# A change to a kernel

A Trainium2 kernel in Tile for eight cores. Each change is traced through the code before it is run; then its result is given, and at the end why.

## The inputs

From the reference program:

~~~python
D_MODEL = 2048
BATCH = 1
SEQ = 512
DEPTH = 2
N_META = 16
BLOCK = 128
PAD_FRONT = BLOCK - N_META
REAL_START = BLOCK
RMS_EPS = 1e-6
NEG_INF = -1e30
LOG_FLOOR = 1e-30
HA = 4
DK_A = 128
DV_A = 128
A_WIDTH = HA * DV_A
CHUNK_A = 16
HB = 16
KVH_B = 2
DH_B = 64
B_WIDTH = HB * DH_B
WINDOW = 128
ROPE_THETA = 10000.0
POOL_WINDOWS = (2, 4, 8, 16)
NG_C = 4
CG_C = 128
C_WIDTH = NG_C * CG_C
MIX_WIDTH = A_WIDTH + B_WIDTH + C_WIDTH
IN_SIZES = (HA * DK_A, HA * DK_A, A_WIDTH, A_WIDTH,
            B_WIDTH, KVH_B * DH_B, KVH_B * DH_B, B_WIDTH,
            C_WIDTH, C_WIDTH)
IN_COLS = sum(IN_SIZES)
kernel_name = "hymba_hgrn2_swa_pool_hybrid"
_drawn_inputs = setup_float32
def setup_float32(seed: int = 0) -> dict:
    key = jax.random.key(0)
    ks = jax.random.split(key, 12)
    f32 = jnp.float32
    return {
        "x": jax.random.normal(ks[0], (BATCH, SEQ, D_MODEL), f32),
        "meta_tokens": jax.random.normal(ks[1], (N_META, D_MODEL), f32),
        "lb_logits": 0.5 * jax.random.normal(ks[2], (DEPTH, HA * DK_A), f32),
        "norm_g": 1.0 + 0.02 * jax.random.normal(ks[3], (DEPTH, D_MODEL), f32),
        "w_in": jax.random.normal(ks[4], (DEPTH, D_MODEL, IN_COLS), f32) * D_MODEL ** -0.5,
        "q_norm_g": 1.0 + 0.02 * jax.random.normal(ks[5], (DEPTH, DH_B), f32),
        "k_norm_g": 1.0 + 0.02 * jax.random.normal(ks[6], (DEPTH, DH_B), f32),
        "attn_sinks": 0.5 * jax.random.normal(ks[7], (DEPTH, HB), f32),
        "hgrn_norm_g": 1.0 + 0.02 * jax.random.normal(ks[8], (DEPTH, DV_A), f32),
        "pool_w": jax.random.normal(ks[9], (DEPTH, NG_C, CG_C, CG_C), f32) * CG_C ** -0.5,
        "pool_scale": 1.0 + 0.02 * jax.random.normal(ks[10], (DEPTH, C_WIDTH), f32),
        "w_out": jax.random.normal(ks[11], (DEPTH, MIX_WIDTH, D_MODEL), f32) * MIX_WIDTH ** -0.5,
    }
def setup_float32(seed=0):
    import zlib
    import numpy as np
    out = dict(_drawn_inputs(seed))
    spreads = {}
    factors = {'lb_logits': 3.598,
     'norm_g': 3.665,
     'q_norm_g': 8.0,
     'k_norm_g': 8.0,
     'attn_sinks': 8.0,
     'hgrn_norm_g': 7.446,
     'pool_scale': 8.0}
    for name, (base, spread) in spreads.items():
        noise = np.random.default_rng([zlib.crc32(name.encode()), seed]).standard_normal(out[name].shape)
        drawn = base * np.exp(spread * noise) if base else spread * noise
        out[name] = __import__('jax').numpy.asarray(drawn.astype(out[name].dtype))
    for name, factor in factors.items():
        out[name] = (out[name] * factor).astype(out[name].dtype)
    return out
def setup_inputs():
    return {k: jnp.asarray(v).astype(jnp.bfloat16) for k, v in setup_float32(0).items()}
~~~

## The kernel

This version passes the check below. Parts that the changes do not touch are left out, as marked.

~~~python
import ml_dtypes
import numpy as np
import concourse.bass as bass
from concourse import mybir
BF = mybir.dt.bfloat16
F32 = mybir.dt.float32
ACT = mybir.ActivationFunctionType
OP = mybir.AluOpType
D = 2048
NM = 16
NT = 528
TS = [272, 256]
T0 = [0, 272]
EPS = 1e-6
FLOOR = 1e-30
NEG = -1e30
ORD = {mybir.EngineType.PE, mybir.EngineType.DVE, mybir.EngineType.Activation}
WINDOWS = (2, 4, 8, 16)
def input_shard_spec():
    return {"w_out": (None, None, ("core_a", "core_b", "hbm"))}
def _constants():
    bf = ml_dtypes.bfloat16
# ... lines 23 to 53 left out
    for g, w in enumerate(WINDOWS):
# ... lines 55 to 58 left out
        dm = d[:16, :16]
        cnt = np.minimum(np.arange(16) + 1, w)[None, :]
        band[g, :16, 384:400] = ((dm >= 0) & (dm < w)) / cnt - (dm == 0)
    c["band"] = band.astype(bf)
    return c
def kernel(tc, ins, outs):
    nc = tc.nc
    V, S, PE, G = nc.vector, nc.scalar, nc.tensor, nc.gpsimd
# ... lines 67 to 71 left out
    P = pool_cm.__enter__()
    inl_cache = {}
    def inl(name):
        if name not in inl_cache:
            inl_cache[name] = nc.inline_tensor(np.ascontiguousarray(cst[name]), name="c_" + name)
        return inl_cache[name]
    def ptile(shape, dt, name):
        return P.tile(shape, dt, name=name)
# ... lines 80 to 83 left out
    def flat(t):
        return t[:].rearrange("p a b -> p (a b)")
# ... lines 86 to 88 left out
    TC = [34, 32]
# ... lines 90 to 118 left out
    def xprep(cc):
        with tc.psum_pool(name="xp", bufs=1) as XP:
            pw_ = XP.tile([128, 512], F32, name="pw0")
            def warmup(n):
                for _ in range(n):
                    PE.matmul(pw_[:], lhsT=ones_b[:], rhs=warm[:], start=True, stop=True)
            ow = flat(win[1][0])
            own = [ow[:, 0:544].rearrange("p (k t) -> p k t", k=16), ow[:, 544:1056].rearrange("p (k t) -> p k t", k=16)]
# ... lines 127 to 134 left out
            psg = XP.tile([128, 32], BF, name="psg")
# ... lines 136 to 145 left out
            for k0, nk in grp:
                pt = XP.tile([128, nk, 66], F32, name=f"pxt{k0}")
                pts.append(pt)
                for k in range(nk):
                    PE.matmul(pt[:, k, :], lhsT=xrow[:, (k0 + k) * 128:(k0 + k + 1) * 128], rhs=dg[:], start=True, stop=True)
            warmup(8)
            for h in range(2):
# ... lines 153 to 162 left out
    def arm(role, cc):
# ... lines 164 to 176 left out
        def load_w(l, j, hf=None):
            o = 0
            ks = slice(0, 16) if hf is None else slice(8 * hf, 8 * hf + 8)
            for c, n in cols[j]:
                nc.sync.dma_start(out=win[l][j][:, ks, o:o + n], in_=w_r[l][:, ks, bass.ds(c, n)])
                o += n
        with tc.sbuf_pool(name="arm" + role, bufs=1) as A1, \
                tc.sbuf_pool(name="wk" + role, bufs=2) as W2, \
                tc.psum_pool(name="pj" + role, bufs=2) as PJ, \
                tc.psum_pool(name="pb" + role, bufs=2) as PB:
            ld = nc.sync.dma_start
            la = nc.scalar.dma_start
            co = pid * 256
            gsr = A1.tile([2, 128], BF, name="gsr")
            sinkb = A1.tile([128, 2, nh], BF, name="sinkb")
            h_lo = r * 4 if isA else r * 4 + 1
            load_w(0, 0)
            load_w(0, 1, 0)
            load_w(0, 1, 1)
            if not isA:
                la(out=rotb[:], in_=inl("rot")[:])
                la(out=bones[:], in_=inl("bones")[:])
                la(out=rows[0:2, 0:64], in_=ins["k_norm_g"][:, :])
                la(out=rows[0:2, 64:128], in_=ins["q_norm_g"][:, :])
                la(out=rows[2:4, 0:64], in_=ins["q_norm_g"][:, :])
                la(out=rows[2:4, 64:128], in_=ins["q_norm_g"][:, :])
                la(out=rows[4:6, :], in_=ins["pool_scale"][:, bass.ds(r * 128, 128)])
                ld(out=sinT[:], in_=inl("sin")[:])
                ld(out=cosT[:], in_=inl("cos")[:])
            load_w(0, 2)
            if isA:
                lvl = A1.tile([128, 8, 128], BF, name="lvl")
                ld(out=lvl[:], in_=inl("lvl").rearrange("p (n i) -> p n i", n=8))
            def smalls(la):
                for l in range(2):
                    la(out=sinkb[:, l, :], in_=ins["attn_sinks"][l:l + 1, bass.ds(h_lo, nh)].to_broadcast([128, nh]))
                la(out=gsr[:], in_=ins["norm_g"][1:2, bass.ds(co, 256)].rearrange("a (c p) -> (a c) p", p=128))
            if not isA:
                smalls(la)
                ld(out=amask[:], in_=inl("amask")[:])
            load_w(0, 3)
            if isA:
                pass
            else:
                band = A1.tile([128, 400], BF, name="band")
                pw = A1.tile([128, 2, 128], BF, name="pw")
                bd = inl("band")
                ld(out=band[:], in_=bd[bass.ds(r, 1)].rearrange("a p f -> p (a f)"))
                for l in range(2):
                    ld(out=pw[:, l, :], in_=ins["pool_w"][l, bass.ds(r, 1)].rearrange("a c d -> c (a d)"))
            load_w(0, 4)
            load_w(0, 5)
            if isA:
                ld(out=rows[0:2, :], in_=ins["lb_logits"][:, bass.ds(r * 128, 128)])
                ld(out=rows[2:4, :], in_=ins["hgrn_norm_g"][:, :])
                ld(out=rows[4:6, 0:64], in_=ins["q_norm_g"][:, :])
                ld(out=rows[4:6, 64:128], in_=ins["k_norm_g"][:, :])
                smalls(ld)
                ld(out=rotb[:], in_=inl("rot")[:])
                ld(out=bones[:], in_=inl("bones")[:])
                ld(out=amask[:], in_=inl("amask")[:])
                ld(out=sinT[:], in_=inl("sin")[:])
                ld(out=cosT[:], in_=inl("cos")[:])
            ld(out=xo[:], in_=ins["x"][0].rearrange("(b p) d -> p b d", p=128)[:, :, bass.ds(co, 256)])
            ld(out=xom[:], in_=ins["meta_tokens"][:, bass.ds(co, 256)])
            ld(out=wout[0][:], in_=ins["w_out"][0].rearrange("(k p) c -> p k c", p=128))
            prm = A1.tile([128, 6], F32, name="prm")
            def params():
                psr = PB.tile([128, 6], BF, name="psr", tag="mi")
                PE.transpose(psr[:], rows[:], ident[0:6, 0:6])
                V.tensor_copy(prm[:], psr[:])
            nsink = A1.tile([128, 2, nh], F32, name="nsink")
            psink = A1.tile([128, 2, nh], F32, name="psink")
            lb = A1.tile([128, 8], F32, name="lb") if isA else None
            gqs = [4] if isA else [0, 2]
            rotg = [[A1.tile([128, 128], BF, name=f"rotg{l}{t}") for t in range(len(gqs))] for l in range(2)]
            gsel = A1.tile([128, 2], F32, name="gsel")
            def setup2():
                params()
                for l in range(2):
                    for t, c in enumerate(gqs):
                        V.tensor_scalar(out=rotg[l][t][:], in0=rotb[:], scalar1=prm[:, c + l:c + l + 1], scalar2=None, op0=OP.mult)
                V.tensor_scalar(out=nsink[:], in0=sinkb[:], scalar1=-1.0, scalar2=None, op0=OP.mult)
                V.tensor_copy(psink[:], sinkb[:])
                if isA:
                    V.tensor_tensor(out=lb[:, 0:1], in0=prm[:, 0:1], in1=prm[:, 1:2], op=OP.max)
                    V.tensor_scalar(out=lb[:, 1:3], in0=prm[:, 0:2], scalar1=lb[:, 0:1], scalar2=None, op0=OP.subtract)
                    S.activation(out=lb[:, 1:3], in_=lb[:, 1:3], func=ACT.Exp)
                    V.tensor_tensor(out=lb[:, 0:1], in0=lb[:, 1:2], in1=lb[:, 2:3], op=OP.add)
                    V.reciprocal(out=lb[:, 0:1], in_=lb[:, 0:1])
                    V.tensor_tensor(out=lb[:, 3:4], in0=lb[:, 2:3], in1=lb[:, 0:1], op=OP.mult)
                    V.tensor_scalar(out=lb[:, 4:5], in0=lb[:, 3:4], scalar1=-1.0, scalar2=1.0, op0=OP.mult, op1=OP.add)
                    V.tensor_scalar(out=lb[:, 5:6], in0=lb[:, 3:4], scalar1=-1.0, scalar2=None, op0=OP.add)
                    V.tensor_scalar(out=lb[:, 6:7], in0=lb[:, 3:4], scalar1=-1.0, scalar2=FLOOR, op0=OP.mult, op1=OP.add)
            def setup3():
                pg = PB.tile([128, 2], BF, name="pg", tag="mi")
                PE.transpose(pg[:], gsr[:], ident[0:2, 0:2])
                V.tensor_copy(gsel[:], pg[:])
            hasLo = True
            hasHi = not isA
            kz, vz = [], []
            for l in range(2):
                kz.append([None, None])
                vz.append([None, None])
                for s in range(2):
                    if (s == 1 and not hasHi):
                        continue
                    kt = A1.tile([128, NT], BF, name=f"kz{l}{s}")
                    vt = A1.tile([128, 5, 128], BF, name=f"vz{l}{s}")
                    G.memset(kt[64 * (1 - s):64 * (1 - s) + 64, :], 0.0)
                    G.memset(vt[:], 0.0)
                    kz[l][s] = kt
                    vz[l][s] = vt
            NPB = 4 if isA else 9
            pbuf = [A1.tile([128, 384], BF, name=f"pbuf{i}") for i in range(NPB)]
            for t in pbuf:
                G.memset(t[:], 0.0)
            pcnt = [0]
            rs = [None, [A1.tile([128, TS[h]], F32, name=f"rs1{h}") for h in range(2)]]
            def hown(h):
                blocks = [(xom[:, :], 16, 0), (xo[:, 0, :], 128, 16), (xo[:, 1, :], 128, 144)] if h == 0 else \
                    [(xo[:, 2, :], 128, 0), (xo[:, 3, :], 128, 128)]
                for c in range(2):
                    pt = PB.tile([128, TS[h]], BF, name="pxo", tag="mi")
                    for t, n, o in blocks:
                        PE.transpose(pt[:, o:o + n], t[:, c * 128:(c + 1) * 128], ident[0:n, 0:n])
                    S.activation(out=h0[h][:, c, :], in_=pt[:], func=ACT.Copy)
            def rs1(h):
                prs = PB.tile([128, TS[h]], F32, name="prs1", tag="big")
                PE.matmul(prs[:], lhsT=ones_f[0:8, :], rhs=rss[h][:], start=True, stop=True)
                S.activation(out=rs[1][h][:], in_=prs[:], func=ACT.Ln, scale=1.0 / D, bias=epsb[:])
                S.activation(out=rs[1][h][:], in_=rs[1][h][:], func=ACT.Exp, scale=-0.5)
            def idle(cnt, n=256):
                if cnt > 0:
                    pwm = PJ.tile([128, 512], F32, name="pwm", tag="pj")
                    for _ in range(cnt):
                        PE.matmul(pwm[:, 0:n], lhsT=ones_b[:], rhs=warm[:, 0:n], start=True, stop=True)
            class Fill:
                def __init__(self):
                    self.q = []
                    self.credit = 0.0
                def add(self, *gs):
                    self.q += gs
                def step(self):
                    while self.q:
                        try:
                            return next(self.q[0])
                        except StopIteration:
                            self.q.pop(0)
                    return None
                def pull(self, us):
                    self.credit = min(self.credit, 0.0) + us
                    while self.credit > 0:
                        c = self.step()
                        if c is None:
                            idle(int(min(self.credit, 1.2) * 0.6 / 0.12))
                            break
                        self.credit -= c
                def until(self, key):
                    while key not in done:
                        assert self.step() is not None, key
                def run(self, g):
                    for c in g:
                        if c:
                            self.pull(c)
                def drain(self):
                    while self.step() is not None:
                        pass
            fill = Fill()
            done = set()
            def proj(l, h, j, dst):
                T = TS[h]
                ps = PJ.tile([128, TS[h]], F32, name="pj", tag="pj")
                order = list(range(16)) if l == 0 else list(range(0, 16, 2)) + list(range(1, 16, 2))
                for i, k in enumerate(order):
                    src = xv[h][:, :, k, :] if l == 0 else hT1[h][:, k, :]
                    PE.matmul(ps[:], lhsT=win[l][j][:, k, :], rhs=src, start=(i == 0), stop=(i == 15))
                    if i < 15:
                        yield 0.13
                if l == 1:
                    V.tensor_tensor(out=dst, in0=ps[:], in1=rs[1][h][:], op=OP.mult)
                else:
                    pv = ps[:].rearrange("p (r t) -> p r t", r=8)
                    parts = [(dst, ps[:])] if h == 1 else \
                        [(dst[:, 16:T].rearrange("p (r t) -> p r t", r=8), pv[:, :, 2:34]),
                         (dst[:, 0:16].rearrange("p (r t) -> p r t", r=8), pv[:, :, 0:2])]
                    for o_, i_ in parts:
                        if isA or j % 2 == 0:
                            S.activation(out=o_, in_=i_, func=ACT.Copy)
                        else:
                            V.tensor_copy(o_, i_)
                done.add((l, h, j))
                yield 0.13
            def sigm(x, T, n, name, full=None):
                if full is not None:
                    et = W2.tile([128, T], F32, name=name, bufs=1)
                    e = et[64:128, :]
                    S.activation(out=e, in_=x, func=ACT.Exp, scale=-1.0)
                    V.tensor_scalar(out=e, in0=e, scalar1=1e18, scalar2=None, op0=OP.min)
                    S.activation(out=e, in_=e, func=ACT.Ln, bias=1.0)
                    S.activation(out=e, in_=e, func=ACT.Exp, scale=-1.0)
                    return et
                e = W2.tile(x.shape, F32, name=name)
                S.activation(out=e[:], in_=x, func=ACT.Exp, scale=-1.0)
                V.tensor_scalar(out=e[:], in0=e[:], scalar1=1e18, scalar2=None, op0=OP.min)
                S.activation(out=e[:], in_=e[:], func=ACT.Ln, bias=1.0)
                S.activation(out=e[:], in_=e[:], func=ACT.Exp, scale=-1.0)
                return e
            def ropenorm(l, h, ti, qs):
                T = TS[h]
                o = T0[h]
                sq = W2.tile([128, T], BF, name="rsq")
                S.activation(out=sq[:], in_=qs, func=ACT.Square)
                pss = PB.tile([128, T], F32, name="pss", tag="big")
                yield 0.6 if l == 0 else 1.3
                PE.matmul(pss[:], lhsT=bones[:], rhs=sq[:], start=True, stop=True)
                rst = W2.tile([128, T], F32, name="rst")
                S.activation(out=rst[:], in_=pss[:], func=ACT.Ln, scale=1.0 / 64, bias=epsb[:])
                S.activation(out=rst[:], in_=rst[:], func=ACT.Exp, scale=-0.5)
                prt = PB.tile([128, T], F32, name="prt", tag="big")
                PE.matmul(prt[:], lhsT=rotg[l][ti][:], rhs=qs, start=True, stop=True)
                t1 = W2.tile([128, T], F32, name="t1")
                t2 = W2.tile([128, T], F32, name="t2")
                V.tensor_tensor(out=t2[:], in0=prt[:], in1=sinT[:, o:o + T], op=OP.mult)
                V.scalar_tensor_tensor(out=t1[:], in0=qs, scalar=prm[:, gqs[ti] + l:gqs[ti] + l + 1],
                                       in1=cosT[:, o:o + T], op0=OP.mult, op1=OP.mult)
                V.tensor_tensor(out=t1[:], in0=t1[:], in1=t2[:], op=OP.add)
                yield 1.6
                return t1, rst
            def vprep(l, h, gv):
                vo = 64 if isA else 0
                blks = [(0, 16, 0), (1, 128, 16), (2, 128, 144)] if h == 0 else [(3, 128, 0), (4, 128, 128)]
                for b, n, o in blks:
                    pt = PB.tile([128, 128], BF, name="pvt", tag="mi")
                    PE.transpose(pt[0:n, :], gv[:, o:o + n], ident[:])
                    for s in range(2):
                        if vz[l][s] is not None:
                            dv, sv = vz[l][s][0:n, b, 64 * s:64 * s + 64], pt[0:n, vo:vo + 64]
                            if s:
                                V.tensor_copy(dv, sv)
                            else:
                                S.activation(out=dv, in_=sv, func=ACT.Copy)
            def attend(l, h, heads, dsts, hook=None):
                blocks = ([0] if l == 0 else []) + [1, 2] if h == 0 else [3, 4]
                t0 = T0[h]
                nH = len(heads)
                h0_ = heads[0][2]
                nsx, psx = nsink[:, l, h0_:h0_ + nH], psink[:, l, h0_:h0_ + nH]
                mx = W2.tile([128, 3 * nH], F32, name="mx")
                den = W2.tile([128, 3 * nH], F32, name="den")
                es = W2.tile([128, 3 * nH], F32, name="es")
                info = []
                for bi, b in enumerate(blocks):
                    nq = 16 if b == 0 else 128
                    row = []
                    for hi_, (qh, side, hi, di) in enumerate(heads):
                        kk = kz[l][side]
                        c = bi * nH + hi_
                        ps = PB.tile([128, 272], F32, name="pS", tag="big")
                        if b == 0:
                            lo, hc = 128, 144
                            PE.matmul(ps[0:16, 128:144], lhsT=qh[:, 0:16], rhs=kk[:, 0:16], start=True, stop=True)
                        else:
                            tb = 16 + 128 * (b - 1)
                            lhs = qh[:, tb - t0:tb - t0 + 128]
                            if b == 1:
                                lo, hc = 128, 272
                                PE.matmul(ps[:, 128:256], lhsT=lhs, rhs=kk[:, tb:tb + 128], start=True, stop=True)
                            else:
                                lo, hc = 0, 272
                                PE.matmul(ps[:, 0:256], lhsT=lhs, rhs=kk[:, tb - 128:tb + 128], start=True, stop=True)
                            PE.matmul(ps[:, 256:272], lhsT=lhs, rhs=kk[:, 0:16], start=True, stop=True)
                        st = W2.tile([128, 272], F32, name="sS", bufs=3 if isA else 6)
                        V.tensor_tensor_reduce(out=st[0:nq, lo:hc], in0=ps[0:nq, lo:hc], in1=amask[0:nq, lo:hc],
# ... lines 451 to 470 left out
                def prep(bi, b, hi_):
# ... lines 472 to 482 left out
                    pt = PB.tile([128, 3, 128], BF, name="pPT", tag="mi")
                    pT = W2.tile([128, 3, 128], BF, name="pT")
# ... lines 485 to 497 left out
                def pv(bi, b, hi_, pT, parts):
                    qh, side, hi, di = heads[hi_]
                    od, lastside = dsts[di]
                    same = [x for x in heads if x[3] == di]
                    first, last = side == same[0][1], side == lastside
                    if b == 0:
                        PE.matmul(od[:, 0:16], lhsT=vz[l][side][0:16, 0, :], rhs=pT[0:16, 0, 0:16],
                                  start=first, stop=last)
                        return
                    tb = 16 + 128 * (b - 1) - t0
                    for q, (pi, vb) in enumerate(parts):
                        PE.matmul(od[:, tb:tb + 128], lhsT=vz[l][side][:, vb, :], rhs=pT[:, pi, :],
                                  start=first and q == 0, stop=last and q == len(parts) - 1)
                items = [(bi, b, x) for bi, b in enumerate(blocks) for x in range(nH)]
                cur = prep(*items[0])
# ... lines 513 to 518 left out
            st_f = [A1.tile([128, 128], F32, name=f"stf{i}") for i in range(2)] if isA else None
            stcnt = [0]
            def hgrn_front(l, h, zqg):
                T = TS[h]
# ... lines 523 to 529 left out
                X = W2.tile([128, 2, T], F32, name="X", bufs=1)
                f = W2.tile([128, T], F32, name="f", bufs=1)
# ... lines 532 to 538 left out
                qf = W2.tile([128, T], F32, name="qf", bufs=1)
                V.tensor_tensor(out=qf[:], in0=zqg[:, 1, :], in1=rq[:], op=OP.mult)
                kq = W2.tile([128, 2, T], BF, name="hkq")
# ... lines 542 to 544 left out
                Wl = [W2.tile([128, T], BF, name=f"Wl{s}") for s in range(7)]
                tot = f
                xa = X[:]
                for s in range(7):
# ... lines 549 to 560 left out
                    ntot = W2.tile([128, T >> (s + 1)], F32, name=f"tot{s}")
# ... lines 562 to 569 left out
                dec = W2.tile([128, 2, T], BF, name="dec")
# ... lines 571 to 575 left out
            def hgrn_mid(l, h, fr, vS):
# ... lines 577 to 579 left out
                for ci, (o, n) in enumerate(chunks):
                    meta = n == 16
                    nlev = 5 if meta else 8
                    am = W2.tile([128, 8, 128], BF, name="am", bufs=4)
                    for hf in range(2):
                        pa = PB.tile([128, 4, 128], F32, name="pa", tag="big")
                        lv = [x for x in range(4 * hf, 4 * hf + 4) if x < nlev]
                        for x in lv:
                            if x == 0:
                                PE.matmul(pa[0:n, 0, 0:n], lhsT=kq[:, 0, o:o + n], rhs=kq[:, 1, o:o + n], start=True, stop=True)
                            else:
                                w = Wl[x - 1][:, o:o + n]
                                PE.matmul(pa[0:n, x - 4 * hf, 0:n], lhsT=w, rhs=w, start=True, stop=True)
                        V.tensor_tensor(out=am[0:n, lv[0]:lv[-1] + 1, 0:n], in0=pa[0:n, 0:len(lv), 0:n],
                                        in1=lvl[0:n, lv[0]:lv[-1] + 1, 0:n], op=OP.mult)
# ... lines 595 to 597 left out
                    pvk = PB.tile([128, 2, 128], BF, name="pvk", tag="mi")
                    PE.transpose(pvk[0:n, 0, :], vS[:, o:o + n], ident[:])
                    PE.transpose(pvk[0:n, 1, :], dec[:, 0, o:o + n], ident[:])
                    vk = W2.tile([128, 2, 128], BF, name="vk", bufs=4)
                    S.activation(out=vk[0:n], in_=pvk[0:n], func=ACT.Copy)
                    stb = None
                    if not meta:
                        stb = W2.tile([128, 128], BF, name="stb", bufs=4)
# ... lines 606 to 608 left out
                    if not (h == 1 and ci == 1):
                        pst = PB.tile([128, 128], F32, name="pst", tag="mi")
                        PE.matmul(pst[:], lhsT=vk[0:n, 1, :], rhs=vk[0:n, 0, :], start=True, stop=True)
                        if meta:
                            V.tensor_copy(st_f[stcnt[0] % 2][:], pst[:])
# ... lines 614 to 620 left out
            def hgrn_back(l, h, fr, zqg, res, dst):
                T = TS[h]
                kq, Wl, dec, tot = fr
                po = PB.tile([128, T], F32, name="po", tag="po", bufs=2)
                for o, n, am, vk, stb in res:
                    nlev = 5 if n == 16 else 8
                    if stb is not None:
                        PE.matmul(po[:, o:o + n], lhsT=stb[:], rhs=dec[:, 1, o:o + n], start=True, stop=False)
                    for x in range(nlev):
                        PE.matmul(po[:, o:o + n], lhsT=vk[0:n, 0, :], rhs=am[0:n, x, 0:n],
                                  start=(stb is None and x == 0), stop=(x == nlev - 1))
                sq = W2.tile([128, T], BF, name="osq", bufs=1)
# ... lines 633 to 635 left out
                gate = W2.tile([128, T], F32, name="gate", bufs=1)
                V.tensor_tensor(out=gate[:], in0=zqg[:, 2, :], in1=rg[:], op=OP.mult)
                yield 0.6
                pss = PB.tile([128, T], F32, name="poss", tag="big")
                PE.matmul(pss[:], lhsT=ones_b[:], rhs=sq[:], start=True, stop=True)
                rst = W2.tile([128, T], F32, name="orst", bufs=1)
                S.activation(out=rst[:], in_=pss[:], func=ACT.Ln, scale=1.0 / 128, bias=epsb[:])
# ... lines 643 to 647 left out
            def projA(l, h, d):
                T = TS[h]
                d["zqg"] = W2.tile([128, 3, T], F32, name="zqg")
                gs = [proj(l, h, t, d["zqg"][:, t, :]) for t in range(2)]
                for nm, j in (("vS", 2), ("qk", 3), ("gv", 4)):
                    d[nm] = W2.tile([128, T], BF, name=nm)
                    gs.append(proj(l, h, j, d[nm][:]))
                gs.append(proj(l, h, 5, d["zqg"][:, 2, :]))
                return gs
            def mixA(l, h, d):
                T = TS[h]
# ... lines 659 to 663 left out
                qh = W2.tile([128, T], BF, name="qh")
# ... lines 665 to 669 left out
                gg = W2.tile([128, T], F32, name="gg", bufs=1)
                V.tensor_tensor(out=gg[0:64], in0=gv[0:64], in1=gr[0:64], op=OP.mult)
                pa = PB.tile([128, T], F32, name="pat", tag="po", bufs=2)
                m0 = W2.tile([128, T], BF, name="m0")
                def back():
                    if "mid" not in d:
                        yield from midA(l, h, d)
                    else:
                        yield 0.6
                    yield from hgrn_back(l, h, fr, zqg, d["mid"], m0[:])
                    send(l, h, "m0", m0)
                yield from attend(l, h, [(qh, 0, 0, 0)], [(pa, 0)], back())
                m1 = W2.tile([128, T], BF, name="m1")
# ... lines 683 to 687 left out
            def frontA(l, h, d):
                d["fr"] = yield from hgrn_front(l, h, d["zqg"])
            def midA(l, h, d):
                d["mid"] = yield from hgrn_mid(l, h, d["fr"], d["vS"])
            def midB(l, h, d):
                yield 0.0
            def frontB(l, h, d):
                T = TS[h]
# ... lines 696 to 698 left out
                qh1 = d["qh1"] = W2.tile([128, T], BF, name="qh1")
# ... lines 700 to 704 left out
                qh2 = d["qh2"] = W2.tile([128, T], BF, name="qh2")
                V.tensor_tensor(out=qh2[:], in0=t1[:], in1=rst[:], op=OP.mult)
            def projB(l, h, d):
                T = TS[h]
                gs = []
                for nm, j in (("kq", 0), ("q2", 1), ("gv", 2), ("u", 3)):
                    d[nm] = W2.tile([128, T], BF, name=nm)
                    gs.append(proj(l, h, j, d[nm][:]))
                d["gs"] = W2.tile([128, 3, T], F32, name="gs")
                gs.append(proj(l, h, 4, d["gs"][:, 1, :]))
                gs.append(proj(l, h, 5, d["gs"][:, 2, :]))
                return gs
            def mixB(l, h, d):
                T = TS[h]
# ... lines 719 to 726 left out
                m1 = W2.tile([128, T], BF, name="m1")
                m2 = W2.tile([128, T], BF, name="m2")
                pa1 = PB.tile([128, T], F32, name="pa1", tag="po", bufs=2)
                pa2 = PB.tile([128, T], F32, name="pa2", tag="po", bufs=2)
                py = []
                def pooling():
                    fill.until((l, h, 3))
                    blks = [(0, 16, 0), (1, 128, 16), (2, 128, 144)] if h == 0 else [(3, 128, 0), (4, 128, 128)]
                    pyt = PB.tile([128, T], F32, name="py", tag="big")
                    py.append(pyt)
                    for b, n, ob in blks:
                        pz = PB.tile([128, 128], F32, name="pz", tag="mi")
                        PE.matmul(pz[0:n, :], lhsT=u[:, ob:ob + n], rhs=pw[:, l, :], start=True, stop=True)
                        z = zt[l][b % 2]
                        if b == 0:
# ... lines 742 to 744 left out
                        if b == 0:
                            PE.matmul(pyt[:, 0:16], lhsT=z[0:16, :], rhs=band[0:16, 384:400], start=True, stop=True)
                        else:
                            zp = zm[l] if b == 1 else zt[l][(b - 1) % 2]
                            if b == 1:
                                PE.matmul(pyt[:, ob:ob + 128], lhsT=zp[0:16, :], rhs=band[0:16, 256:384], start=True, stop=False)
                            else:
                                PE.matmul(pyt[:, ob:ob + 128], lhsT=zp[:], rhs=band[:, 128:256], start=True, stop=False)
                            PE.matmul(pyt[:, ob:ob + 128], lhsT=z[:], rhs=band[:, 0:128], start=False, stop=True)
                def silu(t, j):
                    fill.until((l, h, j))
                    rr = sigm(gs[:, t, :], T, 1, "rr%d" % t)
                    V.tensor_tensor(out=gs[:, t, :], in0=gs[:, t, :], in1=rr[:], op=OP.mult)
                yield from attend(l, h, [(qh1, 1, 0, 0), (qh2, 0, 1, 1), (qh2, 1, 2, 1)], [(pa1, 1), (pa2, 1)], pooling())
                V.tensor_tensor(out=m1[64:128, lo:T], in0=pa1[64:128, lo:T], in1=gs[64:128, 0, lo:T], op=OP.mult)
                if lo:
                    V.memset(m1[64:128, 0:lo], 0.0)
                send(l, h, "m1", m1)
                silu(1, 4)
                m0 = W2.tile([128, T], BF, name="m0")
                V.scalar_tensor_tensor(out=m0[:], in0=py[0][:], scalar=prm[:, 4 + l:5 + l], in1=gs[:, 1, :], op0=OP.mult, op1=OP.mult)
                send(l, h, "m0", m0)
                silu(2, 5)
                V.tensor_tensor(out=m2[:, lo:T], in0=pa2[:, lo:T], in1=gs[:, 2, lo:T], op=OP.mult)
                if lo:
                    V.memset(m2[:, 0:lo], 0.0)
                send(l, h, "m2", m2)
            if not isA:
                zt = [[A1.tile([128, 128], BF, name=f"zt{l}{i}") for i in range(2)] for l in range(2)]
                zm = [A1.tile([16, 128], BF, name=f"zm{l}") for l in range(2)]
            def send(l, h, nm, m):
                buf = rmix[l][h]
                base = (l * 2 + h) * 2
                sa, sb = sems[base], sems[base + 1]
                kw = dict(repeat="R p f -> S p R f")
                if nm == "m0":
                    lo = 0 if isA else 8
                    cc.remote_dma_broadcast_einops(buf[:, lo:lo + 8, :], m[:], remote_sem=sa, **kw)
                elif nm == "m1":
                    p0, lo = (0, 4) if isA else (64, 0)
                    cc.remote_dma_broadcast_einops(buf[p0:p0 + 64, lo:lo + 8, :], m[p0:p0 + 64, :], remote_sem=sb, **kw)
                else:
                    cc.remote_dma_broadcast_einops(buf[:, 4:12, :], m[:], remote_sem=sems[20 + l * 2 + h], **kw)
            PART = {"m0": [(k, k) for k in range(4)] + [(12 + k, 12 + k) for k in range(4)],
                    "m1": [(4 + 2 * k, 4 + k) for k in range(4)],
                    "m2": [(5 + 2 * k, 8 + k) for k in range(4)]}
            SEQ = {(0, 0): ("m2", "m0", "m1"), (0, 1): ("m0", "m1", "m2"), (1, 0): ("m0", "m1", "m2"), (1, 1): ("m2", "m0", "m1")}
            got = set()
            def recv(l, h, nm):
                if (l, h, nm) in got:
                    return
                got.add((l, h, nm))
                buf = rmix[l][h]
                base = (l * 2 + h) * 2
                if nm == "m0":
                    cc.wait_inc(sems[base], 16, acquire=[buf[:, 0:4, :], buf[:, 12:16, :]])
                elif nm == "m1":
                    cc.wait_inc(sems[base + 1], 16, acquire=[buf[:, 4:8, :]])
                else:
                    cc.wait_inc(sems[20 + l * 2 + h], 8, acquire=[buf[:, 8:12, :]])
            def korder(l, h):
                return [(nm, k, sl) for nm in SEQ[l, h] for k, sl in PART[nm]]
            def hv(h, c):
                return hT1[h][:].rearrange("p (r c) t -> p c r t", c=2)[:, c]
            def outproj0(h):
                T = TS[h]
                buf = rmix[0][h]
                hg = W2.tile([128, 2, T], BF, name="hg", bufs=1)
                sq = W2.tile([128, 2, T], BF, name="hsq", bufs=1)
                for c in range(2):
                    ps = PJ.tile([128, T], F32, name="pO", tag="pj")
                    for i, (nm, k, sl) in enumerate(korder(0, h)):
                        recv(0, h, nm)
                        yield 0.13
                        PE.matmul(ps[:], lhsT=wout[0][:, k, c * 128:(c + 1) * 128], rhs=buf[:, sl, :], start=(i == 0), stop=False)
                    PE.matmul(ps[:], lhsT=ident[:], rhs=h0[h][:, c, :], start=False, stop=True)
                    S.activation(out=hg[:, c, :], in_=ps[:], func=ACT.Copy, scale=gsel[:, c:c + 1])
                    cc.remote_dma_broadcast_einops(hv(h, c), hg[:, c, :], remote_sem=sems[8 + 3 * h + c],
                                                   repeat="R p f -> S p R f")
                    S.activation(out=sq[:, c, :], in_=ps[:], func=ACT.Square)
                    if isA:
                        S.activation(out=h1b[h][:, c, :], in_=ps[:], func=ACT.Copy)
                    else:
                        V.tensor_copy(h1b[h][:, c, :], ps[:])
                osq[h] = sq
            osq = {}
            def outproj0b(h):
                T = TS[h]
                sq = osq[h]
                pss = PB.tile([128, T], F32, name="phs", tag="big")
                for c in range(2):
                    PE.matmul(pss[:], lhsT=ones_b[:], rhs=sq[:, c, :], start=(c == 0), stop=(c == 1))
                ssr = W2.tile([1, T], F32, name="ssr", bufs=1)
                if isA:
                    S.activation(out=ssr[:], in_=pss[0:1, :], func=ACT.Copy)
                else:
                    V.tensor_copy(ssr[:], pss[0:1, :])
                s2 = sems[10 + 3 * h]
                cc.remote_dma_broadcast_einops(rss[h][:], ssr[:], remote_sem=s2, repeat="R p f -> S (R p) f")
                for c in range(2):
                    cc.wait_inc(sems[8 + 3 * h + c], 16, acquire=[hv(h, c)])
                cc.wait_inc(s2, 16, acquire=[rss[h][:]])
                yield 0
            def outproj1(h):
                buf = rmix[1][h]
                pss, obs = [], []
                o0 = 16 if h == 0 else 0
                def mm(bb, i, k, sl):
                    PE.matmul(pss[bb][:], lhsT=buf[:, sl, o0 + bb * 128:o0 + bb * 128 + 128], rhs=wout[1][:, k, :],
                              start=(i == 0), stop=False)
                def fin(bb):
                    ps, b = pss[bb], 2 * h + bb
                    for c in range(2):
                        PE.matmul(ps[:, c * 128:(c + 1) * 128], lhsT=h1b[h][:, c, o0 + bb * 128:o0 + bb * 128 + 128], rhs=ident[:],
                                  start=False, stop=(c == 1))
                    ob = W2.tile([128, 256], BF, name="ob")
                    S.activation(out=ob[:], in_=ps[:], func=ACT.Copy)
                    outq.append((b, ob))
                for bb in range(2):
                    pss.append(PJ.tile([128, 256], F32, name="pF", tag="pj"))
                if h == 0:
                    for bb in range(2):
                        for i, (nm, k, sl) in enumerate(korder(1, h)):
                            recv(1, h, nm)
                            yield 0.13
                            mm(bb, i, k, sl)
                        fin(bb)
                else:
                    i = 0
                    for nm in SEQ[1, 1]:
                        recv(1, h, nm)
                        for bb in range(2):
                            for x, (k, sl) in enumerate(PART[nm]):
                                mm(bb, i + x, k, sl)
                            if nm == SEQ[1, 1][-1]:
                                fin(bb)
                        i += len(PART[nm])
                    flush()
                    yield 0.0
            outq = []
            def flush():
                for b, ob in outq:
                    s = sems[14 + b]
                    cc.remote_dma_broadcast_einops(gat[b], ob[:], remote_sem=s, repeat="R p f -> S p R f")
                for b, ob in outq:
                    cc.wait_inc(sems[14 + b], 16, acquire=[gat[b]])
                    nc.sync.dma_start(out=out[0, b * 128:(b + 1) * 128, :], in_=gat[b].rearrange("p r f -> p (r f)"))
                outq.clear()
            mix = mixA if isA else mixB
            prj = projA if isA else projB
            def exhaust(g):
                for _ in g:
                    pass
            def chain(gs):
                for g in gs:
                    yield from g
            def mid(p, f):
                for _ in range(14):
                    yield next(p)
                f()
                yield from p
            def later(f, *a):
                f(*a)
                done.add(f.__name__)
                yield 0.0
            def late_loads():
                prev = None
                for j in range(3, 6):
                    for hf in range(2):
                        head = win[1][j][0:1, 8 * hf, 0:1]
                        if prev is None:
                            G.memset(head, 0.0)
                        else:
                            nc.sync.dma_start(out=head, in_=prev)
                        load_w(1, j, hf)
                        prev = win[1][j][0:1, 8 * hf + 7, 127:128]
                wo = ins["w_out"][1].rearrange("(k p) c -> p k c", p=128)
                for hf in range(2):
                    ks = slice(8 * hf, 8 * hf + 8)
                    nc.sync.dma_start(out=wout[1][0:1, 8 * hf, 0:1], in_=prev)
                    nc.sync.dma_start(out=wout[1][:, ks, :], in_=wo[:, ks, :])
                    prev = wout[1][0:1, 8 * hf + 7, 255:256]
            front = frontA if isA else frontB
            mids = midA if isA else midB
            with tc.manual_schedule(engines=ORD):
                d00, d01, d10, d11 = {}, {}, {}, {}
                p00, p01 = prj(0, 0, d00), prj(0, 1, d01)
                idle(10, 512)
                for j in range(3):
                    load_w(1, j)
            with tc.manual_schedule(engines={mybir.EngineType.PE}):
                if isA:
                    fill.add(p00[0], p00[1], p01[0], p01[1], p00[2], p01[2], p00[3], p01[3], p00[4], p00[5], later(setup2), p01[4], p01[5])
                else:
                    fill.add(p00[0], p00[1], later(setup2), p01[0], p01[1], p00[2], p00[3], p00[4], p00[5], p01[2], p01[3], p01[4], p01[5])
                for _ in range(34):
                    fill.step()
                fill.run(front(0, 0, d00))
                fill.run(mids(0, 0, d00))
                if isA:
                    exhaust(front(0, 1, d01))
                fill.run(mix(0, 0, d00))
                late_loads()
                if not isA:
                    fill.run(front(0, 1, d01))
                fill.add(later(setup3), later(hown, 0), later(hown, 1))
                fill.drain()
                m = mix(0, 1, d01)
                st, nst = (4, 11) if isA else (1, 7)
                for i in range(nst):
                    c = next(m)
                    if i == st:
                        fill.add(outproj0(0))
                    if i:
                        fill.pull(max(c, 0.8))
                fill.drain()
                next(m)
                exhaust(outproj0b(0))
                fill.run(m)
                p10 = prj(1, 0, d10)
                p11 = prj(1, 1, d11)
                fill.add(mid(p10[0], lambda: rs1(0)), p10[1], p10[2], outproj0(1), p10[3], outproj0b(1), *p10[4:])
                fill.add(mid(p11[0], lambda: rs1(1)), *p11[1:])
                fill.run(front(1, 0, d10))
                fill.run(mix(1, 0, d10))
                fill.run(front(1, 1, d11))
                m = mix(1, 1, d11)
                for _ in range(4 if isA else 3):
                    fill.pull(next(m))
                fill.add(outproj1(0))
                fill.run(m)
                fill.drain()
                flush()
                idle(24)
                exhaust(outproj1(1))
    with tc.collective(replica_groups=[list(range(8))], shared_outs=shared, sems=24) as cc:
        with tc.manual_schedule(engines=ORD):
            xprep(cc)
        with tc.If(pid < 4) as cmp:
            arm("A", cc)
        with cmp.Else():
            arm("B", cc)
    pool_cm.__exit__(None, None, None)
~~~

## The check

Each version is built for the chip and then run in the instruction-level simulator with its race detector on. The run must end, and the outputs must be finite and agree with the reference within bounds. A version can fail by a data race, a semaphore race, a deadlock, NaN or inf, wrong values, a read of memory that it has not written, or a refusal by the build. The simulator fills memory that was never written with NaN and refuses most reads of bytes that still belong to an earlier tile. Tile gives a tile its slot at its first write; tiles of one tag take their slots in the order in which the code first writes them, while other ready work may be reordered; a deadlock over slots is found when the kernel is built.

## Change 1, to the kernel above

~~~diff
--- before.py
+++ after.py
@@ -306,9 +306,9 @@
                 PE.matmul(prs[:], lhsT=ones_f[0:8, :], rhs=rss[h][:], start=True, stop=True)
                 S.activation(out=rs[1][h][:], in_=prs[:], func=ACT.Ln, scale=1.0 / D, bias=epsb[:])
                 S.activation(out=rs[1][h][:], in_=rs[1][h][:], func=ACT.Exp, scale=-0.5)
-            def idle(cnt, n=256):
+            def idle(cnt, n=256, last=False):
                 if cnt > 0:
-                    pwm = PJ.tile([128, 512], F32, name="pwm", tag="pj")
+                    pwm = PB.tile([128, 512], F32, name="pwl", tag="big") if last else PJ.tile([128, 512], F32, name="pwm", tag="pj")
                     for _ in range(cnt):
                         PE.matmul(pwm[:, 0:n], lhsT=ones_b[:], rhs=warm[:, 0:n], start=True, stop=True)
             class Fill:
@@ -872,6 +872,8 @@
                 else:
                     i = 0
                     for nm in SEQ[1, 1]:
+                        if nm == "m0":
+                            idle(6, last=True)
                         recv(1, h, nm)
                         for bb in range(2):
                             for x, (k, sl) in enumerate(PART[nm]):
@@ -975,7 +977,7 @@
                 fill.run(m)
                 fill.drain()
                 flush()
-                idle(24)
+                idle(6)
                 exhaust(outproj1(1))
     with tc.collective(replica_groups=[list(range(8))], shared_outs=shared, sems=24) as cc:
         with tc.manual_schedule(engines=ORD):
~~~

### Trace

1. The diff, hunk by hunk.
 - Hunk 1: `idle` gains `last=False`. With `last=True` the warm-up target becomes `PB.tile([128, 512], F32, name="pwl", tag="big")` instead of the PJ tile under tag `pj`.
 - Hunk 2: in the `h == 1` branch of `outproj1`, `idle(6, last=True)` runs just before `recv(1, h, "m0")`. It touches one `big` slot, `ones_b` and `warm[:, 0:256]`.
 - Hunk 3: the call before `exhaust(outproj1(1))` shrinks from `idle(24)` to `idle(6)`, still one `pj` tile.

2. PSUM space. Does a 512-column tile enlarge tag `big`? 512 × 4 bytes is 2048 bytes, exactly one bank. In arm A `pa` is already `[128, 4, 128]` F32, also 2048. In arm B the largest printed `big` tiles are 272 × 4 = 1088 bytes, but PSUM tiles are padded to a bank. The printed tags give PJ `pj` 2, and PB `big` 2, `mi` 2, `po` 2: eight banks before and after. `xprep`'s pool is closed by its `with` before the arms. The limit of eight is met without growth.

3. Operand legality. The matmul writes `pwm[:, 0:256]`, F32, inside one bank, with `lhsT=ones_b[:]` and `rhs=warm[:, 0:256]`. `xprep` already uses `warm[:]` against a `[128, 512]` output, so 256 columns exist, and both operands are read earlier under those names. `PB` is bound by the enclosing `with`; the default `last=False` leaves the calls in `Fill.pull` and `idle(10, 512)` with the same tile.

4. Can the six matmuls damage the open sums? `SEQ[1, 1]` is `("m2", "m0", "m1")`.
 - First trip, m2: `mm(bb, 0 + x, k, sl)` for x = 0..3 on `pss[0]` then `pss[1]`; only i = 0 gives `start=True`. Then i becomes 4.
 - Second trip, m0: idle runs, six matmuls each with `start=True, stop=True` into `pwl`; then indices 4..11 go to both sums without start. Then i is 12.
 - Last trip, m1: indices 12..15, then `fin(bb)` adds the identity products and closes.
 The two sums are therefore open while `start=True` is issued elsewhere. The Trainium skill's PSUM page says a first matmul clears the bits of the whole bank it writes, on the quadrants written, and only that bank. `pwl` is in `PB`, the sums are in `PJ`, and two live tiles do not share a bank. The partial sums keep their bits.

5. Why the tag matters: would the PJ tile have been a problem here? Tag `pj` has two slots, both held by `pss[0]` and `pss[1]`, first written in the m2 trip and released only after `fin`. A third `pj` tile would wait for ever. The added call passes `last=True`, which selects `tag="big"`, so this cycle is absent.

6. Is a `big` slot obtainable at that point? PE order is fixed by `manual_schedule(engines={PE})`. Before it come `fill.run(m)`, `fill.drain()` and `flush()`. The printed `big` tiles of the last mix are `pss`, `prt`, `pS`, `pa`, `poss` and `py`. `py` is the longest held in B: its reader is the `scalar_tensor_tensor` that makes `m0`, before `send(l, h, "m0", m0)`. That reader needs only `py`, `prm` and `gs`, all produced by earlier PE work. None of the printed readers needs a later matmul. Parts of `attend`, `hgrn_mid` and `mixA` are left out; the printed tiles show no `big` tile kept past the mix. Tile orders the first `pwl` write after the old slot's readers, which also closes the bank-collision question.

7. Does a cross-core wait get caught behind the idle? The idle waits for no remote increment of its own. The core's own `send` calls for (1, 1) are in `mix`, issued earlier in code from data already produced by PE. `recv(1, 1, "m0")` still waits 16 on `sems[base]` with the same acquired slices. Semaphore counts and targets are unchanged.

8. Hunk 3. With `idle(6)`, `pwm` takes a `pj` slot, then `pss[0]` and `pss[1]`; the slot of `pwm` is free when its last matmul ends. Earlier `pF` tiles are read by `fin`'s `ACT.Copy`, which depends on nothing later. Eighteen fewer matmuls remove no wait: nothing reads `pwm`. Likewise nothing reads `pwl`, so its contents cannot reach an output.

9. Weighing. No fault was followed to a failure. The riskiest new access is the `start=True` write while two groups are open; the selection of `PB` with `tag="big"` closes it, for both bank separation and slot availability. The residual doubt is a held `big` tile in an unprinted line. The forecast is a pass, with only warm-up timing altered.

Verdict before the run: it passes the check (chance of passing: 94 in 100).

### Result

The version passed the check.

## Why change 1 passed

A near version deadlocked:

~~~text
concourse.bass_interp.DeadlockException: Deadlock detected!
Tile pwm_2039 (needed by I-2040, InstMatmult from kernel.py::313) is waiting for a slot of tag 'pj' of pool 'pjA' (bufs=2); all of that tag's slots are held by pF_2028, pF_2029.
If the tiles on a line above must be live at the same time, raise bufs= for their tag or give some of them another tag.
Core 0, ins I-2041, InstMatmult from kernel.py::313 deadlocked waiting for instruction I-2040, InstMatmult from kernel.py::313 to start in instruction I-2041
Core 0, ins I-2042, InstMatmult from kernel.py::313 deadlocked waiting for instruction I-2041, InstMatmult from kernel.py::313 to start in instruction I-2042
[cut]
~~~

From that version to this one:

~~~diff
--- before.py
+++ after.py
@@ -307,7 +307,7 @@
                 S.activation(out=rs[1][h][:], in_=prs[:], func=ACT.Ln, scale=1.0 / D, bias=epsb[:])
                 S.activation(out=rs[1][h][:], in_=rs[1][h][:], func=ACT.Exp, scale=-0.5)
-            def idle(cnt, n=256):
+            def idle(cnt, n=256, last=False):
                 if cnt > 0:
-                    pwm = PJ.tile([128, 512], F32, name="pwm", tag="pj")
+                    pwm = PB.tile([128, 512], F32, name="pwl", tag="big") if last else PJ.tile([128, 512], F32, name="pwm", tag="pj")
                     for _ in range(cnt):
                         PE.matmul(pwm[:, 0:n], lhsT=ones_b[:], rhs=warm[:, 0:n], start=True, stop=True)
@@ -874,5 +874,5 @@
                     for nm in SEQ[1, 1]:
                         if nm == "m0":
-                            idle(6)
+                            idle(6, last=True)
                         recv(1, h, nm)
                         for bb in range(2):
~~~

The sensitive place is `idle(6, last=True)` inside the `h == 1` loop of `outproj1`. When it runs, both `pF` tiles already hold the `m2` partial sums. They take the two slots of tag `pj` and are freed only after `fin(bb)` copies them, in the `m1` trip.

`manual_schedule` fixes the PE order, so the `m0` and `m1` matmuls and `fin` stand behind the idle matmuls. A third `pj` tile there closes a cycle. The near version's message shows it: `pwm_2039` waits for a slot of `pj` in `pjA` (bufs=2), held by `pF_2028` and `pF_2029`. The two versions differ in `last=True` and in the tile selection.

Now `PB.tile([128, 512], F32, name="pwl", tag="big")` draws on another tag. The printed `big` tiles of the last mix have readers that need no later matmul, so a slot comes free. The idle reads only `ones_b` and `warm`, and nothing reads `pwl`.

The `start=True` writes fall in another bank. The Trainium skill's PSUM page says such a matmul clears written-bits only in the bank holding its output, so the open `pF` sums keep theirs.

Deciding rule: when all slots of its tag are held, a tile cannot take one until a holder is released (message). The 2048-byte `pwl` fills one bank and adds no tag. The simulator pass settles nothing about the chip; no chip run is shown (not run).

The trace in hindsight. The forecast was right. Step 5 decided it: "A third `pj` tile would wait for ever" is what the near version's message reports, with `pF_2028` and `pF_2029` as holders, and `last=True` avoids it. Step 4 recounts correctly: `m2` gives indices 0 to 3, `m0` 4 to 11, `m1` 12 to 15, and only index 0 starts a sum.

Step 6 rests partly on left-out lines of `attend`, `hgrn_mid` and `mixA`, as it says. The pass settles the open doubt of step 9: no unprinted holder of `big` keeps a slot for ever.

To carry over. When a scratch matmul is inserted between the matmuls of open accumulation groups, count the slots of its tag against the tiles those groups still hold, and check that no holder's release stands behind the insertion on the same ordered engine. Check also that its `start=True` falls in another bank.
